# A change to a kernel

A Trainium2 kernel in Tile. Each change is traced through the code before it is run; then its result is given, and at the end why.

## The inputs

From the reference program:

~~~python
D_MODEL = 2048
BATCH = 1
SEQ = 256
DEPTH = 1
ML_HEADS = 8
ML_QK_DIM = D_MODEL // 2 // ML_HEADS
ML_V_DIM = D_MODEL // ML_HEADS
ML_QK_WIDTH = ML_HEADS * ML_QK_DIM
ML_WIDTH = ML_HEADS * ML_V_DIM
GATE_SOFTCAP = 15.0
DN_HEADS = 16
DN_HEAD_DIM = D_MODEL // DN_HEADS
DN_WIDTH = DN_HEADS * DN_HEAD_DIM
CONV_WIDTH = 4
CHUNK = 64
NORM_EPS = 1e-6
IN_SIZES = (ML_QK_WIDTH, ML_QK_WIDTH, ML_WIDTH, ML_WIDTH, ML_WIDTH, ML_HEADS, ML_HEADS,
            3 * DN_WIDTH, DN_WIDTH, DN_HEADS, DN_HEADS,
            D_MODEL, D_MODEL)
IN_DIM = sum(IN_SIZES)
OUT_DIM = ML_WIDTH + DN_WIDTH
MIX_WIDTH = D_MODEL
ATTN_HEAD_DIM = 64
ATTN_WIDTH = MIX_WIDTH // 2
ATTN_HEADS = ATTN_WIDTH // ATTN_HEAD_DIM
DILATION_PATTERNS = ((128, 1), (512, 4), (2048, 16))
QBLK = 128
GLA_WIDTH = MIX_WIDTH - ATTN_WIDTH
GLA_HEADS = 4
GLA_KEY_WIDTH = GLA_WIDTH // 2
GLA_HEAD_DK = GLA_KEY_WIDTH // GLA_HEADS
GLA_HEAD_DV = GLA_WIDTH // GLA_HEADS
GLA_GATE_RANK = 16
GLA_GATE_TAU = 16.0
def setup_inputs(seed=0):
    out = dict(first_inputs(seed))
    for name, value in second_inputs(seed + 1).items():
        if name != "x":
            out[name + "_2"] = value
    return out
def setup_inputs(seed=0):
    import zlib
    import numpy as np
    out = dict(_drawn_inputs(seed))
    spreads = {}
    factors = {'ml_i_bias': 46.945,
     'ml_norm_w': 6.756,
     'dn_norm_w': 3.417,
     'attn_norm_w_2': 3.099,
     'gla_gate_b_fwd_2': 4.585,
     'gla_gate_b_bwd_2': 4.789,
     'gla_norm_w_2': 6.306,
     'ffn_norm_w_2': 4.014,
     'final_norm_w_2': 7.942,
     'rel_bias_table_2': 2.883}
    for name, (base, spread) in spreads.items():
        noise = np.random.default_rng([zlib.crc32(name.encode()), seed]).standard_normal(out[name].shape)
        drawn = base * np.exp(spread * noise) if base else spread * noise
        out[name] = __import__('jax').numpy.asarray(drawn.astype(out[name].dtype))
    for name, factor in factors.items():
        out[name] = (out[name] * factor).astype(out[name].dtype)
    return out
~~~

## The kernel

This version passes the check below. Parts that the changes do not touch are left out, as marked.

~~~python
import math
from collections import deque
from contextlib import ExitStack
import numpy as np
import concourse.bass as bass
import concourse.tile as tile
from concourse import mybir
from concourse._compat import with_exitstack
F32 = mybir.dt.float32
F32R = mybir.dt.float32r
AF = mybir.ActivationFunctionType
ALU = mybir.AluOpType
AX = mybir.AxisListType
PSUM = bass.MemoryType.PSUM
DRAM = bass.MemoryType.DRAM
P = 128
D = 2048
S = 256
EPS = 1e-6
NEG = -1e30
MH, DH, AH, GH = 8, 16, 16, 4
HID = 5632
HALF = HID // 2
C_ID, C_TRIU, C_TRIL, C_MNEG, C_SEG, C_ONE = 0, 128, 256, 384, 512, 768
C_N = 770
V_NW, V_MLN, V_DNN, V_AN, V_GN, V_FN, V_GBF, V_GBB = 0, 16, 32, 33, 49, 57, 73, 77
V_N = 81
def _bucket(rel):
    nb = 16
    ret = np.where(rel > 0, nb, 0)
    n = np.abs(rel)
    me = nb // 2
    large = me + (np.log(np.maximum(n, 1) / me) / math.log(1024 / me) * (nb - me)).astype(np.int64)
    large = np.minimum(large, nb - 1)
    return ret + np.where(n < me, n, large)
# ... lines 36 to 51 left out
class Chunk:
    def __init__(self, src, width, nk, opnd, done, k0=0, narrow=False):
        self.src, self.width, self.nk, self.opnd, self.done, self.k0 = src, width, nk, opnd, done, k0
        self.narrow = narrow
        self.per = max(1, min(nk, 2048 // width))
        self.po = None
class Opnd:
    def __init__(self, n):
        self.t = [None] * n
        self.cols = [0] * n
    def ready(self, k):
        return self.cols[k] == 1
    def part(self, i, k, t):
        a, j = self.t[k][i], self.t[k][2]
        return a[:, j, :] if t is None else a[:, j, t * P:(t + 1) * P]
    def hi(self, k, t=None):
        return self.part(0, k, t)
    def lo(self, k, t=None):
        return self.part(1, k, t)
@with_exitstack
def kernel_body(ctx, tc, a, out, dbg=None):
    nc = tc.nc
    PE, V, A, G, SP = nc.tensor, nc.vector, nc.scalar, nc.gpsimd, nc.sync
    cst = ctx.enter_context(tc.tile_pool(name="cst", bufs=1))
    wp = ctx.enter_context(tc.tile_pool(name="wp", bufs=2))
    ap_ = ctx.enter_context(tc.tile_pool(name="act", bufs=1))
    pg = ctx.enter_context(tc.tile_pool(name="pg", bufs=21))
    hp_ = ctx.enter_context(tc.tile_pool(name="hp", bufs=4))
    mp = ctx.enter_context(tc.tile_pool(name="mp", bufs=4))
    vp = ctx.enter_context(tc.tile_pool(name="vp", bufs=2))
    sm = ctx.enter_context(tc.tile_pool(name="sm", bufs=2))
    pm = ctx.enter_context(tc.tile_pool(name="pm", bufs=4, space=PSUM))
    ps = ctx.enter_context(tc.tile_pool(name="ps", bufs=4, space=PSUM))
    dr = ctx.enter_context(tc.tile_pool(name="dr", bufs=1, space=DRAM))
    uid = [0]
    def nm(s):
        uid[0] += 1
        return f"{s}{uid[0]}"
    def page(dt=F32):
        return pg.tile([P, 1024], dt, tag="pg", name=nm("pg"))
    def half():
        return hp_.tile([P, 512], F32, tag="hp", name=nm("hp"))
    def m15():
        return mp.tile([P, 384], F32, tag="mp", name=nm("mp"))
    def bank():
        return ps.tile([P, 512], F32, tag="sp", name=nm("sp"))
    def small(n, tag, bufs=2, rows=P):
        return sm.tile([rows, n], F32, tag=tag, name=nm(tag), bufs=bufs)
    def v3(t, b):
        return t.rearrange("p (a b) -> p a b", b=b)
    def bc(x, n):
        return x.unsqueeze(2).to_broadcast([x.shape[0], x.shape[1], n])
    def mid(x, n):
        return x.unsqueeze(1).to_broadcast([x.shape[0], n, x.shape[1]])
    def mul(o, x, y):
        V.tensor_tensor(out=o, in0=x, in1=y, op=ALU.mult)
    def ts(o, x, s, op=ALU.mult):
        V.tensor_scalar(out=o, in0=x, scalar1=s, scalar2=None, op0=op)
    def ts2(o, x, s1, s2, op0, op1):
        V.tensor_scalar(out=o, in0=x, scalar1=s1, scalar2=s2, op0=op0, op1=op1)
    def stt(o, x, s, y, op0, op1):
        V.scalar_tensor_tensor(out=o, in0=x, scalar=s, in1=y, op0=op0, op1=op1)
    def act(o, x, f, **kw):
        A.activation(out=o, in_=x, func=f, **kw)
    def mm(o, l, r, start=True, stop=True):
        PE.matmul(o, l, r, start=start, stop=stop)
    con = cst.tile([P, C_N], F32, name="con")
    A.dma_start(out=con[:, :P], in_=a["consts"][:, :P])
# ... lines 120 to 124 left out
    one = con[:, C_ONE:C_ONE + 1]
    mhalf = cst.tile([P, 64], F32, name="mhalf")
    V.memset(mhalf, -0.5)
    def tr(o, x):
        n = x.shape[0]
        PE.transpose(o, x, ident[:n, :n])
    def rsq(o, x, n):
        G.tensor_tensor(out=o, in0=x, in1=mhalf[:x.shape[0], :n], op=ALU.pow)
    xv = a["x"].rearrange("b (t p) d -> p (b t) d", p=P)
    vr = cst.tile([P, 2, P], F32, name="vr")
    vm = cst.tile([V_N, P], F32, name="vm")
    cw = a["dn_conv_w"].rearrange("o j (b p) -> (o j b) p", p=P)
    def vec_load(nme, row, n):
        A.dma_start(out=vm[row:row + n, :], in_=a[nme].rearrange("o (k p) -> (o k) p", p=P))
    vec_load("norm_w", V_NW, 16)
    xin = [page() for _ in range(4)]
    def x_load(c):
        SP.dma_start(out=v3(xin[c], 512), in_=xv[:, :, c * 512:(c + 1) * 512])
    hb_ = cst.tile([P, 48], F32, name="hb_")
    def late_loads():
        for nme, row, n in (("ml_norm_w", V_MLN, 16), ("dn_norm_w", V_DNN, 1), ("attn_norm_w_2", V_AN, 16),
                            ("gla_norm_w_2", V_GN, 8), ("ffn_norm_w_2", V_FN, 16), ("gla_gate_b_fwd_2", V_GBF, 4),
                            ("gla_gate_b_bwd_2", V_GBB, 4)):
            vec_load(nme, row, n)
        A.dma_start(out=vr[:, 0, :], in_=cw[0:128])
        A.dma_start(out=vr[:64, 1, :], in_=cw[128:192])
        A.dma_start(out=con[:, P:], in_=a["consts"][:, P:])
        for nme, c0, n in (("ml_i_bias", 0, 8), ("ml_f_bias", 8, 8), ("dn_a_log", 16, 16), ("dn_dt_bias", 32, 16)):
            A.dma_start(out=hb_[:, c0:c0 + n], in_=a[nme].to_broadcast([P, n]))
    chunks = []
    pieces = []
    def add(ch):
        ci = len(chunks)
        chunks.append(ch)
        m = -(-ch.nk // ch.per)
        k = 0
        for i in range(m):
            n = (ch.nk - k + m - i - 1) // (m - i)
            pieces.append((ch, k, n))
            k += n
        return ci
    raw, split = {}, {}
    def load(i):
        if i >= len(pieces) or i in raw:
            return
        ch, k, n = pieces[i]
        w = wp.tile([P, 2048], F32, tag="wr", name=nm("wr"), bufs=3)
        wv = v3(w[:, :n * ch.width], ch.width)
        c = 0
        for src in ch.src:
            cw_ = src.shape[1]
            SP.dma_start(out=wv[:, :, c:c + cw_],
                         in_=src[(ch.k0 + k) * P:(ch.k0 + k + n) * P, :].rearrange("(k p) n -> p k n", p=P))
            c += cw_
        raw[i] = w
    def cut(i):
        if i >= len(pieces) or i in split:
            return
        ch, k, n = pieces[i]
        w = raw.pop(i)
        sz = n * ch.width
        h = wp.tile([P, 2048], F32R, tag="wh", name=nm("wh"))
        l = wp.tile([P, 2048], F32R, tag="wl", name=nm("wl"))
        A.copy(out=h[:, :sz], in_=w[:, :sz])
        V.tensor_tensor(out=l[:, :sz], in0=w[:, :sz], in1=h[:, :sz].bitcast(F32), op=ALU.subtract)
        split[i] = (v3(h[:, :sz], ch.width), v3(l[:, :sz], ch.width))
    sides = deque()
    def advance():
        for _ in range(len(sides)):
            g = sides.popleft()
            try:
                next(g)
                sides.append(g)
            except StopIteration:
                pass
    def run_stream():
        load(1)
        for i in range(len(pieces)):
            ch, k0, n = pieces[i]
            load(i + 2)
            cut(i)
            cut(i + 1)
            wh, wl = split.pop(i)
            if ch.po is None:
                ch.po = [pm.tile([P, 512], F32, tag="mm", name=nm("mm")) for _ in range(1 if ch.narrow else 2)]
            for j in range(n):
                k = k0 + j
                kk = ch.k0 + k
                while not ch.opnd.ready(kk):
                    assert sides, "operand never ready"
                    advance()
# ... lines 216 to 230 left out
            if k0 + n == ch.nk:
                g = ch.done(ch.po)
                if g is not None:
                    try:
                        next(g)
                        sides.append(g)
                    except StopIteration:
                        pass
        while sides:
            advance()
    def operand(nat, op, k0, kn, scale, hi, lo, j0=0):
        for j in range(0, kn, 2):
            b = bank()
            b3 = v3(b, S)
            w = min(2, kn - j)
            for q in range(w):
                for t in range(2):
                    tr(b3[:, q, t * P:(t + 1) * P], nat[:, t, (j + q) * P:(j + q + 1) * P])
            yield
            for q in range(w):
                h = hi[:, j0 + j + q, :]
                l = lo[:, j0 + j + q, :]
                sc = scale(j + q)
                if sc is None:
                    A.copy(out=h, in_=b3[:, q, :])
                    V.tensor_tensor(out=l, in0=b3[:, q, :], in1=h.bitcast(F32), op=ALU.subtract)
                else:
                    act(h, b3[:, q, :], AF.Copy, scale=sc)
                    stt(l, b3[:, q, :], sc, h.bitcast(F32), ALU.mult, ALU.subtract)
                op.t[k0 + j + q] = (hi, lo, j0 + j + q)
                op.cols[k0 + j + q] = 1
            yield
    vt = cst.tile([P, 192 + V_N], F32, name="vt")
    nwt = cst.tile([P, 16], F32, name="nwt")
    def conv_w(j, blk):
        return vt[:, j * 48 + blk:j * 48 + blk + 1]
    def vec(row):
        return vt[:, 192 + row:193 + row]
    def new_act():
        h = ap_.tile([P, 16, S], F32R, tag="ah", name=nm("ah"))
        l = ap_.tile([P, 16, S], F32R, tag="al", name=nm("al"))
        return h, l
# ... lines 273 to 283 left out
        V.tensor_copy(out=nwt, in_=b[:, 0:16])
# ... lines 285 to 291 left out
        V.tensor_copy(out=vt, in_=b[:, :192 + V_N])
# ... lines 293 to 296 left out
        V.tensor_reduce(out=ms, in_=v3(ssx, 4), axis=AX.X, op=ALU.add)
# ... lines 298 to 302 left out
    rstd = cst.tile([P, 2], F32, name="rstd")
    rstdh = cst.tile([P, 2], F32, name="rstdh")
    rstdq = cst.tile([P, 2], F32, name="rstdq")
    def evac(o, po, sc, w=512):
        act(o[:, 0, :], po[0][:, :w], AF.Copy, scale=sc[:, 0:1])
        ts(o[:, 1, :], po[1][:, :w], sc[:, 1:2])
# ... lines 309 to 313 left out
        V.reciprocal(out=d, in_=d)
# ... lines 315 to 321 left out
    beta = cst.tile([P, 32], F32, name="beta")
    ngam = cst.tile([P, 32], F32, name="ngam")
    egam = cst.tile([P, 32], F32, name="egam")
    kdec = cst.tile([P, 32], F32, name="kdec")
    gsc = dr.tile([32, P], F32, name="gsc")
    def turn(po, w, sc, o):
        x = m15()[:w, :S]
        A.copy(out=x, in_=po[0][:w, :S])
        yield
        b = bank()
        for t in range(2):
            tr(b[:, t * w:(t + 1) * w], x[:, t * P:(t + 1) * P])
        yield
        for t in range(2):
            ts(o[:, t, :], b[:, t * w:(t + 1) * w], sc[:, t:t + 1])
    def first_gates(po):
        n = cst.tile([P, 2, 48], F32, name="fg")
        yield from turn(po, 48, rstd, n)
        sides.append(ml_if(n[:, :, 32:48]))
        yield from dn_ba(n[:, :, 0:32])
    def dn_ba(n3):
# ... lines 343 to 346 left out
        V.reciprocal(out=beta, in_=e)
        x = small(32, "bax", 1)
        V.tensor_tensor(out=v3(x, 16), in0=n3[:, :, 16:32], in1=mid(hb_[:, 32:48], 2), op=ALU.add)
        ab = small(32, "baa", 1)
        act(ab, x, AF.Abs)
        act(ab, ab, AF.Exp, scale=-1.0)
# ... lines 353 to 362 left out
        b2 = bank()
# ... lines 364 to 367 left out
        V.tensor_tensor(out=kdec, in0=b2[:, 0:32], in1=ngam, op=ALU.add)
        act(kdec, kdec, AF.Exp)
        gm = small(32, "bagm", 1)
        V.tensor_copy(out=gm, in_=b[:, 0:32])
        yield
        b = bank()
        tr(b[:32, :P], gm)
        gt = small(P, "bagt", 1, rows=32)
        V.tensor_copy(out=gt, in_=b[:32, :P])
        SP.dma_start(out=gsc, in_=gt)
        yield
    def conv_chunk(po, blk, dst, key):
        n = page()
        n3 = v3(n, 512)
        evac(n3, po, rstd)
        yield
        c = page()
        c3 = v3(c, S)
        for hp in range(2):
            b = bank()
            b3 = v3(b, S)
            for q in range(2):
                for t in range(2):
                    tr(b3[:, q, t * P:(t + 1) * P], n3[:, t, (2 * hp + q) * P:(2 * hp + q + 1) * P])
            yield
            for q in range(2):
                h = 2 * hp + q
                act(c3[:, h, :], b3[:, q, :], AF.Copy, scale=conv_w(3, blk + h))
                for s in (1, 2, 3):
                    stt(c3[:, h, s:], b3[:, q, :S - s], conv_w(3 - s, blk + h), c3[:, h, s:], ALU.mult, ALU.add)
            yield
        th = page()
        act(th, c, AF.Tanh, scale=0.5)
        stt(c, th, 1.0, c, ALU.add, ALU.mult)
        dst[key] = c3
        yield
    opb = Opnd(16)
    def silu2(o, po, sch, w=512):
        for t in range(2):
            act(o[:, t, :], po[t][:, :w], AF.Tanh, scale=sch[:, t:t + 1])
        for t in range(2):
            stt(o[:, t, :], o[:, t, :], 1.0, po[t][:, :w], ALU.add, ALU.mult)
    def dn_z(po, st):
        z = page()
        z3 = v3(z, 512)
        silu2(z3, po, rstdh)
        st["z"] = z3
        yield
    def dn_group(g, st):
        gb = page()
        gb3 = v3(gb, P)
        src = bass.AP(tensor=gsc.tensor, offset=gsc[4 * g:4 * g + 1, :].offset, ap=[[0, P], [16 * P, 2], [1, 512]])
        G.dma_start(out=v3(gb, 512), in_=src)
        V.tensor_tensor(out=gb3, in0=gb3, in1=mid(mneg, 8), op=ALU.add)
        for u in range(8):
            col = (u // 4) * 16 + 4 * g + u % 4
            act(gb3[:, u, :], gb3[:, u, :], AF.Exp, bias=ngam[:, col:col + 1])
        while "k" not in st:
            yield
        kT = st["k"]
        lt = page()
        lt3 = v3(lt, P)
        for c in range(2):
            b = bank()
            for h in range(4):
                s = slice(c * P, (c + 1) * P)
                mm(v3(b, P)[:, h, :], kT[:, h, s], kT[:, h, s])
            yield
            mul(lt[:, c * 512:(c + 1) * 512], b, gb[:, c * 512:(c + 1) * 512])
        dg = page()
        mul(v3(dg, P), lt3, mid(ident, 8))
        n2 = small(16, "n2")
        V.tensor_reduce(out=n2[:, 8:16], in_=v3(dg, P), axis=AX.X, op=ALU.add)
        ts(n2[:, 8:16], n2[:, 8:16], 4 * EPS, ALU.add)
        rr = small(16, "rr")
        rsq(rr[:, 8:16], n2[:, 8:16], 8)
        yield
        cc = small(8, "cc")
        bt = beta.rearrange("p (c h) -> p c h", c=2)[:, :, 4 * g:4 * g + 4]
        mul(cc, rr[:, 8:16], rr[:, 8:16])
        mul(v3(cc, 4), v3(cc, 4), bt)
        ysc = small(8, "ysc")
        stt(ysc, n2[:, 8:16], 0.5, rr[:, 8:16], ALU.mult, ALU.mult)
        kd = kdec[:, 4 * g:4 * g + 4]
        mul(lt3, lt3, bc(cc, P))
        yield
        li = dr.tile([8, 4, 32, 32], F32, name=f"li{g}")
        xo = dr.tile([8, 4, 32, 32], F32, name=f"xo{g}")
        yo = dr.tile([8, 4, 32, 32], F32, name=f"yo{g}")
        for q in range(4):
            r = slice(32 * q, 32 * q + 32)
            G.dma_start(out=li[:, q, :, :].rearrange("u s t -> s u t"), in_=lt3[r, :, r])
        nb = page()[:32, :]
        n3 = v3(nb, 32)
        G.dma_start(out=nb, in_=li.rearrange("u q s t -> (u q) (s t)"))
        xb = page()[:32, :]
        x3 = v3(xb, 32)
# ... lines 465 to 468 left out
        G.memset(y, 0.0)
        x = half()
        xh3 = v3(x, 64)
        G.memset(x, 0.0)
        yield
        tp = page()[:32, :]
        for j in range(31):
            m_ = 31 - j
            t3 = tp[:, :m_ * (j + 1)].rearrange("p (a b) -> p a b", b=j + 1)
            mul(t3, n3[:, j, j + 1:32].unsqueeze(2).to_broadcast([32, m_, j + 1]),
                x3[:, j, 0:j + 1].unsqueeze(1).to_broadcast([32, m_, j + 1]))
            V.tensor_tensor(out=x3[:, j + 1:32, 0:j + 1], in0=x3[:, j + 1:32, 0:j + 1], in1=t3, op=ALU.subtract)
            if j % 4 == 3:
                yield
        V.tensor_copy(out=v3(tp, 32), in_=x3.rearrange("p a b -> p b a"))
        G.dma_start(out=xo.rearrange("u q s t -> (u q) (s t)"), in_=xb)
        G.dma_start(out=yo.rearrange("u q s t -> (u q) (s t)"), in_=tp)
        for q in range(4):
            r = slice(32 * q, 32 * q + 32)
            if q < 3:
                G.dma_start(out=xh3[r, :, 32 * (q % 2):32 * (q % 2) + 32], in_=xo[:, q, :, :].rearrange("u s t -> s u t"))
            G.dma_start(out=y3[r, :, r], in_=yo[:, q, :, :].rearrange("u s t -> s u t"))
        while "q" not in st:
            yield
        qT = st["q"]
        sq = page()
        act(sq, qT.rearrange("p a b -> p (a b)"), AF.Square)
        yield
        b = bank()
        sq3 = v3(sq, S)
        for c in range(2):
            for h in range(4):
                mm(b[:, c * 4 + h:c * 4 + h + 1], sq3[:, h, c * P:(c + 1) * P], one)
        yield
        ts(n2[:, 0:8], b[:, 0:8], 4 * EPS, ALU.add)
        rsq(rr[:, 0:8], n2[:, 0:8], 8)
        ke = page()
        ke3 = v3(ke, P)
        for c in range(2):
            b = bank()
            for h in range(4):
                s = slice(c * P, (c + 1) * P)
                mm(v3(b, P)[:, h, :], kT[:, h, s], qT[:, h, s])
            yield
            mul(ke[:, c * 512:(c + 1) * 512], b, gb[:, c * 512:(c + 1) * 512])
        m = half()
        m3 = v3(m, 64)
        def tile_mm(o, l, r_, row, col):
            PE.matmul(o, l, r_, start=True, stop=True, tile_position=(row, col))
        b = bank()
        for u in range(8):
# ... lines 520 to 526 left out
        b2 = bank()
# ... lines 528 to 540 left out
        V.tensor_copy(out=m[64:128, :], in_=b[64:128, :])
# ... lines 542 to 561 left out
        kn = half()
        b3 = bank()
# ... lines 564 to 575 left out
        A.copy(out=s1, in_=b)
# ... lines 577 to 581 left out
        A.copy(out=o[:, 0:512], in_=b0)
# ... lines 583 to 589 left out
        V.tensor_tensor(out=yy[:, 512:], in0=yy[:, 512:], in1=tmp, op=ALU.subtract)
# ... lines 591 to 606 left out
        V.tensor_tensor(out=o[:, 512:], in0=o[:, 512:], in1=b, op=ALU.add)
        sq = page()
        act(sq, o, AF.Square)
        so = small(8, "so")
        V.tensor_reduce(out=so, in_=v3(sq, P), axis=AX.X, op=ALU.add)
# ... lines 612 to 627 left out
        hi, lo = page(F32R), page(F32R)
        yield from operand(v3(o, 512), opb, 4 * g, 4, lambda j: vec(V_DNN), v3(hi, S), v3(lo, S))
    opa = Opnd(16)
    mem_ = cst.tile([P, 16], F32, name="mem_")
    aco = cst.tile([P, 16], F32, name="aco")
    msc = dr.tile([8, S], F32, name="msc")
    def ml_if(src):
        n = small(32, "if", 1)
        n3 = v3(n, 16)
        yield
        V.tensor_tensor(out=n3, in0=src, in1=mid(hb_[:, 0:16], 2), op=ALU.add)
        act(n, n, AF.Tanh, scale=1.0 / 15)
# ... lines 640 to 643 left out
        act(x, x, AF.Exp, scale=-1.0)
# ... lines 645 to 648 left out
        bi = bank()
# ... lines 650 to 658 left out
        V.tensor_copy(out=lf, in_=bf[:8, :S])
        V.tensor_tensor_scan(out=ff, data0=lf, data1=lf, initial=0.0, op0=ALU.add, op1=ALU.bypass)
        V.tensor_tensor(out=aa, in0=bi[:8, :S], in1=ff, op=ALU.subtract)
        V.tensor_tensor_scan(out=gg, data0=aa, data1=aa, initial=0.0, op0=ALU.max, op1=ALU.max)
        V.tensor_tensor(out=ff, in0=ff, in1=gg, op=ALU.add)
        ts(gg, gg, -1.0)
        SP.dma_start(out=msc, in_=gg)
# ... lines 666 to 671 left out
        V.tensor_copy(out=aco, in_=b[:, 0:16])
        act(mem_, b[:, 16:32], AF.Exp, scale=-1.0)
        yield
    def to_T(po, sc, dst, key):
        n = page()
        n3 = v3(n, 512)
        evac(n3, po, sc)
        yield
        c = page()
        c3 = v3(c, S)
        for hp in range(2):
            b = bank()
            b3 = v3(b, S)
            for q in range(2):
                for t in range(2):
                    tr(b3[:, q, t * P:(t + 1) * P], n3[:, t, (2 * hp + q) * P:(2 * hp + q + 1) * P])
            yield
            if hp:
                V.tensor_copy(out=c[:, 512:], in_=b)
            else:
                A.copy(out=c[:, :512], in_=b)
        dst[key] = c3
        yield
    def ml_v(po, st):
        x = vp.tile([P, 4, 257], F32, tag="vx", name=nm("vx"))
        for t in range(2):
            o = x[:, 2 * t:2 * t + 2, 0:256]
            if t:
                ts(o, v3(po[t], 256), rstd[:, t:t + 1])
            else:
                act(o, v3(po[t], 256), AF.Copy, scale=rstd[:, t:t + 1])
        V.memset(x[:, :, 256:257], 1.0)
        st["v"] = x
        yield
    def ml_o(po, st):
        o = page()
        o3 = v3(o, 512)
        for t in range(2):
            act(o3[:, t, :], po[t], AF.Tanh, scale=rstdh[:, t:t + 1])
        st["o"] = o
        yield
    def ml_z(po, st):
        z = page()
        silu2(v3(z, 512), po, rstdh)
        o = st["o"]
        stt(z, o, 1.0, z, ALU.add, ALU.mult)
        st["g"] = z
        yield
# ... lines 720 to 723 left out
        gb = gst["gb"]
# ... lines 725 to 761 left out
        V.tensor_tensor(out=v3(den, 2), in0=v3(den, 2), in1=v3(mem_, 8)[:, :, 2 * p:2 * p + 2], op=ALU.max)
        V.reciprocal(out=den, in_=den)
# ... lines 764 to 781 left out
        hi, lo = page(F32R), page(F32R)
# ... lines 783 to 785 left out
    hw = [None] * 4
    ssh = cst.tile([P, 8], F32, name="ssh")
    ssw = cst.tile([P, 8], F32, name="ssw")
    rf = cst.tile([P, 2], F32, name="rf")
    p2 = cst.tile([P, 2], F32, name="p2")
    p2h = cst.tile([P, 2], F32, name="p2h")
    p2a = cst.tile([P, 2], F32, name="p2a")
    p2g = cst.tile([P, 2], F32, name="p2g")
    st_y = {"n": 0}
    def y_gate(po, key, st):
        t_ = page()
        for t in range(2):
            act(v3(t_, 512)[:, t, :], po[t], AF.Tanh, scale=rstdh[:, t:t + 1])
        st[key] = t_
        yield
    def y_b(po, n, st):
        xr = page()
        G.dma_start(out=v3(xr, 512), in_=xv[:, :, n * 512:(n + 1) * 512])
        fb = half()
        G.dma_start(out=fb, in_=a["final_norm_w"].unsqueeze(0)[:, n * 512:(n + 1) * 512].to_broadcast([P, 512]))
        g = v3(st["gb"], 512)
        for t in range(2):
            stt(g[:, t, :], g[:, t, :], 1.0, po[t], ALU.add, ALU.mult)
        st["x"], st["fb"] = xr, fb
        yield
    def y_a(po, n, st):
# ... lines 812 to 815 left out
        ga, gb, xr, fb = st["ga"], st["gb"], st["x"], st["fb"]
        V.tensor_tensor(out=ga, in0=ga, in1=gb, op=ALU.add)
# ... lines 818 to 824 left out
        hw[n] = h
# ... lines 826 to 850 left out
        yield from operand(v3(h, 512), op2, 4 * n, 4, lambda j: vec(V_AN + 4 * n + j), act2["t"][0], act2["t"][1], 4 * n)
    def y_gate_last(po, key, st):
        yield from y_gate(po, key, st)
        st_y["gates"] = True
    opm = Opnd(16)
    zsc = dr.tile([16, 512], F32, name="zsc")
    def bias_rows():
        oh = hp_.tile([32, 512], F32, tag="hp", name="oh")
        lc = hp_.tile([16, 512], F32, tag="hp", name="lc")
        tb = small(16, "tb", 1, rows=32)
        G.dma_start(out=oh, in_=a["tables"][0:32, :])
        G.dma_start(out=lc, in_=a["tables"][32:48, :])
        G.dma_start(out=tb, in_=a["rel_bias_table_2"])
# ... lines 864 to 867 left out
        V.tensor_tensor(out=lc, in0=b[:16, :], in1=lc, op=ALU.add)
        G.dma_start(out=zsc, in_=lc)
        yield
    def at_v(po, dst, key):
        n = page()
        evac(v3(n, 512), po, p2)
        dst[key] = v3(n, 512)
        yield
    def at_group(g, st):
        while "v" not in st or "k" not in st or "q" not in st:
            yield
        q, k, v = st["q"], st["k"], st["v"]
        o = page()
        o4 = o.rearrange("p (t h d) -> p t h d", t=2, h=8)
        for h in range(8):
            head = 8 * g + h
            bi = m15()
            z = zsc[head:head + 1, :]
            G.dma_start(out=bi, in_=bass.AP(tensor=z.tensor, offset=z.offset, ap=[[1, P], [1, 384]]))
            r = slice(64 * (h % 2), 64 * (h % 2) + 64)
            b = bank()
            for i in range(2):
                t = 1 - i
                mm(b[:, i * S:(i + 1) * S], q[r, h // 2, t * P:(t + 1) * P], k[r, h // 2, :])
            yield
            s = half()
            ov = bass.AP(tensor=bi.tensor, offset=bi.offset + 383, ap=[list(bi.ap[0]), [-P, 2], [-1, S]])
            V.tensor_tensor(out=v3(s, S), in0=v3(b, S), in1=ov, op=ALU.add)
            mx = small(2, "mx")
            V.tensor_reduce(out=mx, in_=v3(s, S), axis=AX.X, op=ALU.max, negate=True)
            if h % 2 == 0:
                sums = small(4, "sums")
            for i in range(2):
                t = 1 - i
                c = (h % 2) + 2 * t
                act(s[:, i * S:(i + 1) * S], s[:, i * S:(i + 1) * S], AF.Exp, bias=mx[:, i:i + 1],
                    accum_out=sums[:, c:c + 1])
            yield
            b = bank()
            b3 = v3(b, S)
            for i in range(2):
                t = 1 - i
                for kt in range(2):
                    tr(b3[:, kt, t * P:(t + 1) * P], s[:, i * S + kt * P:i * S + (kt + 1) * P])
            yield
            pt = half()
            A.copy(out=pt, in_=b)
            yield
            if h % 2 == 0:
                bo = bank()
                bo4 = bo[:, 0:256].rearrange("p (t h d) -> p t h d", t=2, h=2)
            for t in range(2):
                for kt in range(2):
                    mm(bo4[:, t, h % 2, :], v3(pt, S)[:, kt, t * P:(t + 1) * P], v[:, kt, h * 64:(h + 1) * 64],
                       start=(kt == 0), stop=(kt == 1))
            if h % 2 == 1:
                yield
                V.reciprocal(out=sums, in_=sums)
                for t in range(2):
                    mul(o4[:, t, h - 1:h + 1, :], bo4[:, t, :, :], bc(sums[:, 2 * t:2 * t + 2], 64))
        if dbg is not None and "at" in dbg:
            G.dma_start(out=dbg["at"].rearrange("(t p) d -> p t d", p=P)[:, :, g * 512:(g + 1) * 512], in_=v3(o, 512))
        yield
        hi, lo = page(F32R), page(F32R)
        yield from operand(v3(o, 512), opm, 4 * g, 4, lambda j: None, v3(hi, S), v3(lo, S))
    gst = {}
    def gla_lr(po):
        n = small(64, "glr", 1)
        n3 = v3(n, 32)
        yield from turn(po, 32, p2, n3)
        gw = page()[:16, :]
        for i, nme in enumerate(("gla_gate_w_fwd_2", "gla_gate_w_bwd_2")):
            G.dma_start(out=gw[:, i * 512:(i + 1) * 512], in_=a[nme].rearrange("o r c -> (o r) c"))
        yield
        lr = []
        for i in range(2):
            b = bank()
            for t in range(2):
                tr(b[:16, t * P:(t + 1) * P], n3[:, t, i * 16:(i + 1) * 16])
            l_ = m15()[:16, :S]
            V.tensor_copy(out=l_, in_=b[:16, :S])
            lr.append(l_)
        yield
        gst["G"] = []
        for i in range(2):
            x = page()
            e = page()
            for hp in range(2):
                b = bank()
                for q in range(2):
                    h = 2 * hp + q
                    mm(b[:, q * S:(q + 1) * S], gw[:, i * 512 + h * P:i * 512 + (h + 1) * P], lr[i])
                yield
                for q in range(2):
                    h = 2 * hp + q
                    act(x[:, h * S:(h + 1) * S], b[:, q * S:(q + 1) * S], AF.Identity,
                        bias=vec((V_GBB if i else V_GBF) + h))
            act(e, x, AF.Abs)
            act(e, e, AF.Exp, scale=-1.0)
            act(e, e, AF.Ln, bias=1.0)
            stt(x, x, 0.0, e, ALU.min, ALU.subtract)
            yield
            for h in range(4):
                s_ = slice(h * S, (h + 1) * S)
                if i:
                    r0, r1 = e[:, s_], x[:, s_]
                    V.tensor_tensor_scan(out=r0[:, ::-1], data0=seg, data1=r1[:, ::-1], initial=0.0,
                                         op0=ALU.mult, op1=ALU.add)
                else:
                    V.tensor_tensor_scan(out=e[:, s_], data0=seg, data1=x[:, s_], initial=0.0,
                                         op0=ALU.mult, op1=ALU.add)
            gst["G"].append(v3(e, S))
            yield
    def gla_v(po, i):
        n = page()
        evac(v3(n, 512), po, p2)
        gst[f"v{i}"] = n
        yield
# ... lines 986 to 1061 left out
    def gla_r(po, i):
        s = page()
        s3 = v3(s, 512)
        silu2(s3, po, p2h)
        while "f" not in gst:
            yield
        f = gst["f"]
        o = v3(gst["o"][i], 512)
        for t in range(2):
            for q in range(2):
                c = slice(q * 256, (q + 1) * 256)
                stt(o[:, t, c], o[:, t, c], f[:, t * 4 + 2 * i + q:t * 4 + 2 * i + q + 1], s3[:, t, c], ALU.mult, ALU.mult)
        if dbg is not None and "gl" in dbg:
            G.dma_start(out=dbg["gl"].rearrange("(t p) d -> p t d", p=P)[:, :, i * 512:(i + 1) * 512], in_=o)
        yield
        hi, lo = page(F32R), page(F32R)
        yield from operand(o, opm, 8 + 4 * i, 4, lambda j: vec(V_GN + 4 * i + j), v3(hi, S), v3(lo, S))
    op3 = Opnd(16)
    act3 = {}
    ss3 = cst.tile([P, 8], F32, name="ss3")
    r3 = cst.tile([P, 2], F32, name="r3")
    r3h = cst.tile([P, 2], F32, name="r3h")
    sc3 = cst.tile([P, 2], F32, name="sc3")
# ... lines 1085 to 1106 left out
    gate = {}
    def ff_gate(po, key, w):
        s = page()
        s3 = v3(s[:, :2 * w], w)
        silu2(s3, po, r3h, w)
        gate[key] = s3
        yield
    def ff_up(po, key, w, hf, k0):
        s3 = gate.pop(key)
        for t in range(2):
            stt(s3[:, t, :], po[t][:, :w], sc3[:, t:t + 1], s3[:, t, :], ALU.mult, ALU.mult)
        yield
        hi, lo = page(F32R), page(F32R)
        yield from operand(s3, opf[hf], k0, w // P, lambda j: None, v3(hi, S), v3(lo, S))
    ss4 = cst.tile([P, 8], F32, name="ss4")
    fin = {}
    def ff_down(po, n, hf):
# ... lines 1124 to 1127 left out
        if hf == 1:
            jk = half()
            for t in range(2):
                act(jk, h[:, t, :], AF.Square, accum_out=ss4[:, t * 4 + n:t * 4 + n + 1])
            if n % 2 == 0:
                fin["p"] = page()
            fb = fin["p"][:, (n % 2) * 512:(n % 2) * 512 + 512]
            G.dma_start(out=fb, in_=a["final_norm_w_2"].unsqueeze(0)[:, n * 512:(n + 1) * 512].to_broadcast([P, 512]))
            fin[n] = fb
            if n == 3:
                m_ = small(2, "ms2")
                V.tensor_reduce(out=m_, in_=v3(ss4, 4), axis=AX.X, op=ALU.add)
                ts2(m_, m_, 1.0 / D, EPS, ALU.mult, ALU.add)
                r4 = small(2, "r4")
                rsq(r4, m_, 2)
                ov = out.rearrange("b (t p) d -> p (b t) d", p=P)
                for q in range(4):
                    hq = v3(hw[q], 512)
                    for t in range(2):
                        stt(hq[:, t, :], hq[:, t, :], r4[:, t:t + 1], fin[q], ALU.mult, ALU.mult)
                    SP.dma_start(out=ov[:, :, q * 512:(q + 1) * 512], in_=hq)
    w1 = a["w_in"].rearrange("o k n -> (o k) n")
    wo = a["w_out"].rearrange("o k n -> (o k) n")
    w2 = a["w_in_2"].rearrange("o k n -> (o k) n")
# ... lines 1152 to 1155 left out
    def with_side(gen, *more):
        def done(po):
            for m_ in more:
                sides.append(m_)
            return gen(po)
        return done
    def c1(col, done, w=512):
        add(Chunk([w1[:, col:col + w]], w, 16, op1, done))
    for g in range(4):
        st = {}
        base = 8208 + 512 * g
        if g == 0:
            add(Chunk([w1[:, 16400:16432], w1[:, 8192:8208]], 48, 16, op1, first_gates, narrow=True))
        c1(base, lambda po, st=st, g=g: (sides.append(dn_group(g, st)), conv_chunk(po, 4 * g, st, "q"))[1])
        c1(base + 2048, lambda po, st=st, g=g: conv_chunk(po, 16 + 4 * g, st, "k"))
        c1(base + 4096, lambda po, st=st, g=g: conv_chunk(po, 32 + 4 * g, st, "v"))
        c1(base + 6144, lambda po, st=st: dn_z(po, st))
    for G4 in range(2):
        gs = {}
        def ml_q(po, gs=gs, G4=G4):
            gb = page()
            gs["gb"] = gb
            src = bass.AP(tensor=msc.tensor, offset=msc[4 * G4:4 * G4 + 1, :].offset, ap=[[0, P], [1, 1024]])
            G.dma_start(out=gb, in_=src)
            return to_T(po, rstdq, gs, "q")
# ... lines 1181 to 1187 left out
    for n in range(4):
        st = {}
# ... lines 1190 to 1193 left out
        add(Chunk([wo[0:2048, c]], 512, 16, opa, lambda po, st=st, n=n: y_a(po, n, st)))
    def c2(col, done, w=512):
        add(Chunk([w2[:, col:col + w]], w, 16, op2, done))
    c2(3072, lambda po: (sides.append(bias_rows()), to_T(po, p2g, gst, "q"))[1])
    c2(3584, lambda po: to_T(po, p2, gst, "k"))
    add(Chunk([w2[:, 6144:6176]], 32, 16, op2, gla_lr, narrow=True))
    c2(4096, lambda po: gla_v(po, 0))
    c2(4608, lambda po: (sides.append(gla_heads()), gla_v(po, 1))[1])
    for g in range(2):
        st = {}
        c2(512 * g, lambda po, st=st: to_T(po, p2a, st, "q"))
        c2(1024 + 512 * g, lambda po, st=st: to_T(po, p2, st, "k"))
        c2(2048 + 512 * g, lambda po, st=st, g=g: (sides.append(at_group(g, st)), at_v(po, st, "v"))[1])
    for i in range(2):
        c2(5120 + 512 * i, lambda po, i=i: gla_r(po, i))
    for n in range(4):
        add(Chunk([wo2[:, n * 512:(n + 1) * 512]], 512, 16, opm, lambda po, n=n: mix_out(po, n)))
    for hf in range(2):
        off = 0
# ... lines 1213 to 1223 left out
_INS = ["x", "norm_w", "w_in", "ml_i_bias", "ml_f_bias", "ml_norm_w", "dn_conv_w", "dn_a_log", "dn_dt_bias",
# ... lines 1225 to 1227 left out
def kernel(**inputs):
# ... lines 1229 to 1236 left out
    for key, arr in arrays.items():
        args[key[3:-5]] = nc.dram_tensor(key, arr.shape, mybir.dt.from_np(arr.dtype), kind="ExternalInput").ap()
    out = nc.dram_tensor("out_0_dram", (1, S, D), F32, kind="ExternalOutput").ap()
    with tile.TileContext(nc) as tc:
        kernel_body(tc, args, out)
    r = run_bass_kernel_spmd(nc, [arrays], core_ids=[0])
    return r.results[0]["out_0_dram"]
~~~

## The check

Each version is built for the chip and then run in the instruction-level simulator with its race detector on. The run must end, and the outputs must be finite and agree with the reference within bounds. A version can fail by a data race, a semaphore race, a deadlock, NaN or inf, wrong values, a read of memory that it has not written, or a refusal by the build. The simulator fills memory that was never written with NaN and refuses most reads of bytes that still belong to an earlier tile. Tile gives a tile its slot at its first write; tiles of one tag take their slots in the order in which the code first writes them, while other ready work may be reordered; a deadlock over slots is found when the kernel is built.

## Change 1, to the kernel above

~~~diff
--- before.py
+++ after.py
@@ -18,6 +18,9 @@
 S = 256
 EPS = 1e-6
 NEG = -1e30
+WD = 4
+HP = 200
+JY = 1
 MH, DH, AH, GH = 8, 16, 16, 4
 HID = 5632
 HALF = HID // 2
@@ -189,6 +192,9 @@
         V.tensor_tensor(out=l[:, :sz], in0=w[:, :sz], in1=h[:, :sz].bitcast(F32), op=ALU.subtract)
         split[i] = (v3(h[:, :sz], ch.width), v3(l[:, :sz], ch.width))
     sides = deque()
+    def wait(n):
+        for _ in range(n):
+            yield
     def advance():
         for _ in range(len(sides)):
             g = sides.popleft()
@@ -202,8 +208,9 @@
         for i in range(len(pieces)):
             ch, k0, n = pieces[i]
             load(i + 2)
-            cut(i)
-            cut(i + 1)
+            with tc.high_priority(offset=HP):
+                cut(i)
+                cut(i + 1)
             wh, wl = split.pop(i)
             if ch.po is None:
                 ch.po = [pm.tile([P, 512], F32, tag="mm", name=nm("mm")) for _ in range(1 if ch.narrow else 2)]
@@ -232,7 +239,8 @@
                 g = ch.done(ch.po)
                 if g is not None:
                     try:
-                        next(g)
+                        with tc.high_priority(offset=HP):
+                            next(g)
                         sides.append(g)
                     except StopIteration:
                         pass
@@ -375,12 +383,14 @@
         gt = small(P, "bagt", 1, rows=32)
         V.tensor_copy(out=gt, in_=b[:32, :P])
         SP.dma_start(out=gsc, in_=gt)
+        done.add("dn")
         yield
     def conv_chunk(po, blk, dst, key):
         n = page()
         n3 = v3(n, 512)
         evac(n3, po, rstd)
         yield
+        dst[key + "n"] = True
         c = page()
         c3 = v3(c, S)
         for hp in range(2):
@@ -413,7 +423,26 @@
         silu2(z3, po, rstdh)
         st["z"] = z3
         yield
+    done = set()
     def dn_group(g, st):
+        while "dn" not in done or "q" not in st:
+            yield
+        qT = st["q"]
+        sq = page()
+        act(sq, qT.rearrange("p a b -> p (a b)"), AF.Square)
+        yield
+        b = bank()
+        sq3 = v3(sq, S)
+        for c in range(2):
+            for h in range(4):
+                mm(b[:, c * 4 + h:c * 4 + h + 1], sq3[:, h, c * P:(c + 1) * P], one)
+        yield
+        n2 = small(16, "n2")
+        rr = small(16, "rr")
+        ts(n2[:, 0:8], b[:, 0:8], 4 * EPS, ALU.add)
+        rsq(rr[:, 0:8], n2[:, 0:8], 8)
+        while "kn" not in st:
+            yield
         gb = page()
         gb3 = v3(gb, P)
         src = bass.AP(tensor=gsc.tensor, offset=gsc[4 * g:4 * g + 1, :].offset, ap=[[0, P], [16 * P, 2], [1, 512]])
@@ -422,6 +451,8 @@
         for u in range(8):
             col = (u // 4) * 16 + 4 * g + u % 4
             act(gb3[:, u, :], gb3[:, u, :], AF.Exp, bias=ngam[:, col:col + 1])
+            if u % 4 == 3:
+                yield
         while "k" not in st:
             yield
         kT = st["k"]
@@ -436,10 +467,8 @@
             mul(lt[:, c * 512:(c + 1) * 512], b, gb[:, c * 512:(c + 1) * 512])
         dg = page()
         mul(v3(dg, P), lt3, mid(ident, 8))
-        n2 = small(16, "n2")
         V.tensor_reduce(out=n2[:, 8:16], in_=v3(dg, P), axis=AX.X, op=ALU.add)
         ts(n2[:, 8:16], n2[:, 8:16], 4 * EPS, ALU.add)
-        rr = small(16, "rr")
         rsq(rr[:, 8:16], n2[:, 8:16], 8)
         yield
         cc = small(8, "cc")
@@ -451,6 +480,14 @@
         kd = kdec[:, 4 * g:4 * g + 4]
         mul(lt3, lt3, bc(cc, P))
         yield
+        ke, ke3 = gb, gb3
+        for c in range(2):
+            b = bank()
+            for h in range(4):
+                s = slice(c * P, (c + 1) * P)
+                mm(v3(b, P)[:, h, :], kT[:, h, s], qT[:, h, s])
+            yield
+            mul(ke[:, c * 512:(c + 1) * 512], b, gb[:, c * 512:(c + 1) * 512])
         li = dr.tile([8, 4, 32, 32], F32, name=f"li{g}")
         xo = dr.tile([8, 4, 32, 32], F32, name=f"xo{g}")
         yo = dr.tile([8, 4, 32, 32], F32, name=f"yo{g}")
@@ -470,47 +507,25 @@
         x = half()
         xh3 = v3(x, 64)
         G.memset(x, 0.0)
-        yield
-        tp = page()[:32, :]
+        yield from wait(WD)
+        tp = m15()[:32, :]
         for j in range(31):
             m_ = 31 - j
             t3 = tp[:, :m_ * (j + 1)].rearrange("p (a b) -> p a b", b=j + 1)
             mul(t3, n3[:, j, j + 1:32].unsqueeze(2).to_broadcast([32, m_, j + 1]),
                 x3[:, j, 0:j + 1].unsqueeze(1).to_broadcast([32, m_, j + 1]))
             V.tensor_tensor(out=x3[:, j + 1:32, 0:j + 1], in0=x3[:, j + 1:32, 0:j + 1], in1=t3, op=ALU.subtract)
-            if j % 4 == 3:
+            if j % JY == JY - 1:
                 yield
-        V.tensor_copy(out=v3(tp, 32), in_=x3.rearrange("p a b -> p b a"))
+        V.tensor_copy(out=n3, in_=x3.rearrange("p a b -> p b a"))
         G.dma_start(out=xo.rearrange("u q s t -> (u q) (s t)"), in_=xb)
-        G.dma_start(out=yo.rearrange("u q s t -> (u q) (s t)"), in_=tp)
+        G.dma_start(out=yo.rearrange("u q s t -> (u q) (s t)"), in_=nb)
         for q in range(4):
             r = slice(32 * q, 32 * q + 32)
             if q < 3:
                 G.dma_start(out=xh3[r, :, 32 * (q % 2):32 * (q % 2) + 32], in_=xo[:, q, :, :].rearrange("u s t -> s u t"))
             G.dma_start(out=y3[r, :, r], in_=yo[:, q, :, :].rearrange("u s t -> s u t"))
-        while "q" not in st:
-            yield
-        qT = st["q"]
-        sq = page()
-        act(sq, qT.rearrange("p a b -> p (a b)"), AF.Square)
-        yield
-        b = bank()
-        sq3 = v3(sq, S)
-        for c in range(2):
-            for h in range(4):
-                mm(b[:, c * 4 + h:c * 4 + h + 1], sq3[:, h, c * P:(c + 1) * P], one)
-        yield
-        ts(n2[:, 0:8], b[:, 0:8], 4 * EPS, ALU.add)
-        rsq(rr[:, 0:8], n2[:, 0:8], 8)
-        ke = page()
-        ke3 = v3(ke, P)
-        for c in range(2):
-            b = bank()
-            for h in range(4):
-                s = slice(c * P, (c + 1) * P)
-                mm(v3(b, P)[:, h, :], kT[:, h, s], qT[:, h, s])
-            yield
-            mul(ke[:, c * 512:(c + 1) * 512], b, gb[:, c * 512:(c + 1) * 512])
+        yield from wait(WD)
         m = half()
         m3 = v3(m, 64)
         def tile_mm(o, l, r_, row, col):
@@ -877,59 +892,57 @@
         while "v" not in st or "k" not in st or "q" not in st:
             yield
         q, k, v = st["q"], st["k"], st["v"]
-        o = page()
-        o4 = o.rearrange("p (t h d) -> p t h d", t=2, h=8)
-        for h in range(8):
-            head = 8 * g + h
-            bi = m15()
-            z = zsc[head:head + 1, :]
-            G.dma_start(out=bi, in_=bass.AP(tensor=z.tensor, offset=z.offset, ap=[[1, P], [1, 384]]))
-            r = slice(64 * (h % 2), 64 * (h % 2) + 64)
+        hi, lo = page(F32R), page(F32R)
+        hi3, lo3 = v3(hi, S), v3(lo, S)
+        for b2 in range(4):
+            sums = small(4, "sums")
+            pts = []
+            for h in range(2):
+                head = 8 * g + 2 * b2 + h
+                bi = m15()
+                z = zsc[head:head + 1, :]
+                G.dma_start(out=bi, in_=bass.AP(tensor=z.tensor, offset=z.offset, ap=[[1, P], [1, 384]]))
+                r = slice(64 * h, 64 * h + 64)
+                b = bank()
+                for i in range(2):
+                    t = 1 - i
+                    mm(b[:, i * S:(i + 1) * S], q[r, b2, t * P:(t + 1) * P], k[r, b2, :])
+                yield
+                s = half()
+                ov = bass.AP(tensor=bi.tensor, offset=bi.offset + 383, ap=[list(bi.ap[0]), [-P, 2], [-1, S]])
+                V.tensor_tensor(out=v3(s, S), in0=v3(b, S), in1=ov, op=ALU.add)
+                mx = small(2, "mx")
+                V.tensor_reduce(out=mx, in_=v3(s, S), axis=AX.X, op=ALU.max, negate=True)
+                for i in range(2):
+                    act(s[:, i * S:(i + 1) * S], s[:, i * S:(i + 1) * S], AF.Exp, bias=mx[:, i:i + 1],
+                        accum_out=sums[:, 2 * h + i:2 * h + i + 1])
+                yield
+                V.reciprocal(out=sums[:, 2 * h:2 * h + 2], in_=sums[:, 2 * h:2 * h + 2])
+                for i in range(2):
+                    ts(s[:, i * S:(i + 1) * S], s[:, i * S:(i + 1) * S], sums[:, 2 * h + i:2 * h + i + 1])
+                b = bank()
+                b3 = v3(b, S)
+                for i in range(2):
+                    t = 1 - i
+                    for kt in range(2):
+                        tr(b3[:, kt, t * P:(t + 1) * P], s[:, i * S + kt * P:i * S + (kt + 1) * P])
+                yield
+                pt = half()
+                A.copy(out=pt, in_=b)
+                pts.append(v3(pt, S))
+                yield
             b = bank()
-            for i in range(2):
-                t = 1 - i
-                mm(b[:, i * S:(i + 1) * S], q[r, h // 2, t * P:(t + 1) * P], k[r, h // 2, :])
-            yield
-            s = half()
-            ov = bass.AP(tensor=bi.tensor, offset=bi.offset + 383, ap=[list(bi.ap[0]), [-P, 2], [-1, S]])
-            V.tensor_tensor(out=v3(s, S), in0=v3(b, S), in1=ov, op=ALU.add)
-            mx = small(2, "mx")
-            V.tensor_reduce(out=mx, in_=v3(s, S), axis=AX.X, op=ALU.max, negate=True)
-            if h % 2 == 0:
-                sums = small(4, "sums")
-            for i in range(2):
-                t = 1 - i
-                c = (h % 2) + 2 * t
-                act(s[:, i * S:(i + 1) * S], s[:, i * S:(i + 1) * S], AF.Exp, bias=mx[:, i:i + 1],
-                    accum_out=sums[:, c:c + 1])
-            yield
-            b = bank()
-            b3 = v3(b, S)
-            for i in range(2):
-                t = 1 - i
-                for kt in range(2):
-                    tr(b3[:, kt, t * P:(t + 1) * P], s[:, i * S + kt * P:i * S + (kt + 1) * P])
-            yield
-            pt = half()
-            A.copy(out=pt, in_=b)
-            yield
-            if h % 2 == 0:
-                bo = bank()
-                bo4 = bo[:, 0:256].rearrange("p (t h d) -> p t h d", t=2, h=2)
-            for t in range(2):
-                for kt in range(2):
-                    mm(bo4[:, t, h % 2, :], v3(pt, S)[:, kt, t * P:(t + 1) * P], v[:, kt, h * 64:(h + 1) * 64],
-                       start=(kt == 0), stop=(kt == 1))
-            if h % 2 == 1:
-                yield
-                V.reciprocal(out=sums, in_=sums)
-                for t in range(2):
-                    mul(o4[:, t, h - 1:h + 1, :], bo4[:, t, :, :], bc(sums[:, 2 * t:2 * t + 2], 64))
-        if dbg is not None and "at" in dbg:
-            G.dma_start(out=dbg["at"].rearrange("(t p) d -> p t d", p=P)[:, :, g * 512:(g + 1) * 512], in_=v3(o, 512))
-        yield
-        hi, lo = page(F32R), page(F32R)
-        yield from operand(v3(o, 512), opm, 4 * g, 4, lambda j: None, v3(hi, S), v3(lo, S))
+            for kt in range(2):
+                for h in range(2):
+                    c = 64 * h
+                    PE.matmul(b[c:c + 64, :S], v[:, kt, (2 * b2 + h) * 64:(2 * b2 + h + 1) * 64], pts[h][:, kt, :],
+                              start=(kt == 0), stop=(kt == 1), tile_position=(0, c))
+            yield
+            A.copy(out=hi3[:, b2, :], in_=b[:, :S])
+            V.tensor_tensor(out=lo3[:, b2, :], in0=b[:, :S], in1=hi3[:, b2, :].bitcast(F32), op=ALU.subtract)
+            opm.t[4 * g + b2] = (hi3, lo3, b2)
+            opm.cols[4 * g + b2] = 1
+            yield
     gst = {}
     def gla_lr(po):
         n = small(64, "glr", 1)
@@ -1129,23 +1142,28 @@
             jk = half()
             for t in range(2):
                 act(jk, h[:, t, :], AF.Square, accum_out=ss4[:, t * 4 + n:t * 4 + n + 1])
-            if n % 2 == 0:
-                fin["p"] = page()
-            fb = fin["p"][:, (n % 2) * 512:(n % 2) * 512 + 512]
+            fb = half()
             G.dma_start(out=fb, in_=a["final_norm_w_2"].unsqueeze(0)[:, n * 512:(n + 1) * 512].to_broadcast([P, 512]))
-            fin[n] = fb
-            if n == 3:
-                m_ = small(2, "ms2")
-                V.tensor_reduce(out=m_, in_=v3(ss4, 4), axis=AX.X, op=ALU.add)
-                ts2(m_, m_, 1.0 / D, EPS, ALU.mult, ALU.add)
-                r4 = small(2, "r4")
-                rsq(r4, m_, 2)
-                ov = out.rearrange("b (t p) d -> p (b t) d", p=P)
-                for q in range(4):
-                    hq = v3(hw[q], 512)
-                    for t in range(2):
-                        stt(hq[:, t, :], hq[:, t, :], r4[:, t:t + 1], fin[q], ALU.mult, ALU.mult)
-                    SP.dma_start(out=ov[:, :, q * 512:(q + 1) * 512], in_=hq)
+            if n < 3:
+                yield
+                mul(h, h, mid(fb, 2))
+                return
+            m_ = small(2, "ms2")
+            V.tensor_reduce(out=m_, in_=v3(ss4, 4), axis=AX.X, op=ALU.add)
+            ts2(m_, m_, 1.0 / D, EPS, ALU.mult, ALU.add)
+            r4 = small(2, "r4")
+            rsq(r4, m_, 2)
+            ov = out.rearrange("b (t p) d -> p (b t) d", p=P)
+            for q in range(4):
+                hq = v3(hw[q], 512)
+                for t in range(2):
+                    if q == 3:
+                        stt(hq[:, t, :], hq[:, t, :], r4[:, t:t + 1], fb, ALU.mult, ALU.mult)
+                    elif t == 0 and q != 1:
+                        act(hq[:, t, :], hq[:, t, :], AF.Copy, scale=r4[:, t:t + 1])
+                    else:
+                        ts(hq[:, t, :], hq[:, t, :], r4[:, t:t + 1])
+                    (SP if t else A).dma_start(out=ov[:, t, q * 512:(q + 1) * 512], in_=hq[:, t, :])
     w1 = a["w_in"].rearrange("o k n -> (o k) n")
     wo = a["w_out"].rearrange("o k n -> (o k) n")
     w2 = a["w_in_2"].rearrange("o k n -> (o k) n")
@@ -1164,9 +1182,9 @@
     for g in range(4):
         st = {}
         base = 8208 + 512 * g
+        c1(base, lambda po, st=st, g=g: (sides.append(dn_group(g, st)), conv_chunk(po, 4 * g, st, "q"))[1])
         if g == 0:
             add(Chunk([w1[:, 16400:16432], w1[:, 8192:8208]], 48, 16, op1, first_gates, narrow=True))
-        c1(base, lambda po, st=st, g=g: (sides.append(dn_group(g, st)), conv_chunk(po, 4 * g, st, "q"))[1])
         c1(base + 2048, lambda po, st=st, g=g: conv_chunk(po, 16 + 4 * g, st, "k"))
         c1(base + 4096, lambda po, st=st, g=g: conv_chunk(po, 32 + 4 * g, st, "v"))
         c1(base + 6144, lambda po, st=st: dn_z(po, st))
@@ -1201,9 +1219,9 @@
     c2(4608, lambda po: (sides.append(gla_heads()), gla_v(po, 1))[1])
     for g in range(2):
         st = {}
+        c2(2048 + 512 * g, lambda po, st=st, g=g: (sides.append(at_group(g, st)), at_v(po, st, "v"))[1])
         c2(512 * g, lambda po, st=st: to_T(po, p2a, st, "q"))
         c2(1024 + 512 * g, lambda po, st=st: to_T(po, p2, st, "k"))
-        c2(2048 + 512 * g, lambda po, st=st, g=g: (sides.append(at_group(g, st)), at_v(po, st, "v"))[1])
     for i in range(2):
         c2(5120 + 512 * i, lambda po, i=i: gla_r(po, i))
     for n in range(4):
@@ -1237,7 +1255,7 @@
     for key, arr in arrays.items():
         args[key[3:-5]] = nc.dram_tensor(key, arr.shape, mybir.dt.from_np(arr.dtype), kind="ExternalInput").ap()
     out = nc.dram_tensor("out_0_dram", (1, S, D), F32, kind="ExternalOutput").ap()
-    with tile.TileContext(nc) as tc:
+    with tile.TileContext(nc, schedule_with_timeline_sim=True) as tc:
         kernel_body(tc, args, out)
     r = run_bass_kernel_spmd(nc, [arrays], core_ids=[0])
     return r.results[0]["out_0_dram"]
~~~

### Trace

1. Hunks in the diff's order.
- Constants `WD`, `HP`, `JY`: numbers only.
- `wait(n)`: a generator of bare yields.
- `run_stream`: `cut` and the first `next(g)` run under `tc.high_priority`; tags `wr`, `wh`, `wl` and whatever `done` allocates.
- `dn_ba`: adds "dn" to the set `done`.
- `conv_chunk`: sets `dst[key + "n"]`.
- `dn_group`: q norm moved first; new waits; `ke` now aliases `gb`; `tp` moves from tag `pg` to `mp`; the transposed inverse goes into `nb`; more yields.
- `at_group`: normalises before the transposes, forms the transposed output by column-tiled matmuls, and writes `hi`/`lo` directly.
- `ff_down`: gains a yield and a return for n<3, weight in tag `hp`, output DMA per `t`.
- Chunk order: q before the gates; attention v before q and k.
- `TileContext` gets a scheduling option.

2. Does raising the priority of `cut` break the slots? `cut(i)` and `cut(i+1)` are written in the same order as before. `wh` has 2 slots, and pieces i and i+1 fill both; piece i's matmuls precede piece i+2's first write in the code. Slots of one tag go in code order, so priority cannot give piece i+2 a slot before piece i+1. This closes. A `StopIteration` raised inside the `with` still reaches the `except`, if the context manager follows the ordinary Python protocol.

3. Who writes `done` before it is read? `done = set()` runs in `kernel_body` before any generator starts; `dn_ba` resolves it by closure when it runs. The `done` inside `with_side` and the `c1` parameter are other scopes. `done.add("dn")` follows `SP.dma_start(out=gsc, in_=gt)`, and `beta`, `ngam`, `kdec` are written earlier in `dn_ba`. So `while "dn" not in done or "q" not in st` places the read of `gsc` after its write in the trace, although the gates chunk now follows q for g=0. This closes on that `while`.

4. Does q as the first chunk read `rstd` too early? `evac(n3, po, rstd)` now runs at once after the first 16 operand blocks, while `first_gates` had two yields before using `rstd`. The writer of `rstd` is in `startup`, partly left out, and so is the rest of `run_stream`, so how many advances fall between is not printed. It stays an unresolved risk, not a finding.

5. The q norm. `sq3[:, h, c*P:(c+1)*P]` against `one` gives columns c*4+h of `b`, 0 to 7, each a single start/stop matmul. `n2[:, 0:8]` and `rr[:, 0:8]` are filled there; columns 8:16 are filled from `dg` later. Same tile, disjoint columns, each written before its read. Tags `n2` and `rr` have 2 slots, so two groups may be live. A third group's first write comes two full groups of four 16-block chunks later. The number of yields in one group is about 31 for the loop, 8 for the two waits and some tens more. Whether two groups suffice depends on the advance rate, in the left-out part of `run_stream`. The printed lines show no third holder.

6. `ke, ke3 = gb, gb3`. `lt` takes `gb` at both c before this. Then `mul(ke[:, c*512:...], b, gb[...])` reads and writes the same addresses with the same pattern, one PSUM input and one SBUF input; VectorE allows one PSUM tensor input. c=0 touches 0:512 and c=1 touches 512:1024, so no half is multiplied twice. No printed line reads the plain `gb` afterwards; the later middle of `dn_group` is left out.

7. `tp = m15()[:32, :]` has 384 columns. Use is (31-j)(j+1): j=0 gives 31, j=15 gives 256, j=30 gives 31. The maximum is 256, so it fits. The full 1024-column copy no longer uses `tp`: `V.tensor_copy(out=n3, in_=x3...)` writes all 32x32 of `nb`, after the last VectorE read of `n3` in the trace. The DMA to `yo` then reads `nb`, ordered by Tile's dependency. Each `mul` into `t3` is read by the next subtract before the next overwrite. With `JY = 1`, `j % 1 == 0` yields every trip. This closes.

8. Pages. `dn_group` loses the separate `ke` and `tp` pages, but holds `nb`, `xb`, `y`, `lt` and `gb` for more advances, while the next group brings its own q, k, v and z pages. `at_group` loses `o`. `ff_down` loses `fin["p"]`. The total cannot be formed without the left-out lines; the change removes pages but lengthens lives against 21 slots.

9. `at_group`, first trip g=0, b2=0. `sums` columns are 2h+i: 0,1 for h=0 and 2,3 for h=1. Each pair is written by `accum_out` before `V.reciprocal(out=sums[:, 2*h:2*h+2], ...)`, so no unwritten column is read. `ts` scales query rows of `s` by their own reciprocal; `i` means query tile 1-i in both exp and transpose, so the pairing holds. The transposes fill all four 128-column quarters of `b`, and `pt` is [key, kt, query].

10. The output matmul. lhsT is `v[:, kt, 64 columns]`, K=128, M=64, N=256; output `b[c:c+64, :S]`, c=0 or 64. Is the interleaving kt outer, h inner a danger to accumulation? The order is h0 start, h1 start, h0 add, h1 add. The Trainium skill's PSUM page says that a first matmul clears the bits over the bank only in the 32-partition quadrants it writes, and that groups in different quadrants are independent. c=0 owns quadrants 0 and 1, c=64 owns 2 and 3, so h1's start leaves h0's bits alone. The same page lets different column tiles write one bank at once; the hazard is for different row tiles, and both use row 0. The position matches the output's start partition. This closes.

11. Layout. Partition 64h+d of block b2 is feature (2*b2+h)*64+d, token on the free axis: exactly what `operand` made from block j of the old `o`. Last trip g=1, b2=3 sets `opm.t[7]`. `hi3` is rounded by ScalarE into F32R and `lo3` is `b` minus that, as `operand` does; both are traced before `cols = 1`. PSUM reads by ScalarE and VectorE of one bank are serialised by Tile.

12. Tag `hp` in attention: live tiles are `pt` of h=0, then `s` of h=1, then `pt` of h=1 after the last read of that `s`. That is 2 across the yields, 4 even if both groups overlap, within 4 slots. Column heads `q[r, b2, ...]` equal the old `h // 2`. With v first, the `while` still waits for all three keys.

13. `ff_down`. For n<3 the squares into `ss4` precede `mul(h, h, mid(fb, 2))`; [P,2,512] matches. For n=3 `stt` applies `fb` to q=3 only, the others get only `r4`, so each quarter gets its weight once. The old `fin[q]` gave the same product. Must the n=2 `mul` be traced before n=3's scaling? It needs one advance during the last chunk; that call is in the left-out part of `run_stream`. DMA pieces `ov[:, t, ...]` cover both t for four q, disjoint, issued from SP and ACT, and each waits for its scaled half. As a generator it needs its caller to return it; those lines are left out. For hf=0 the first `next(g)` runs it to its yield after the additions, and a later advance ends it.

14. Weighing. No printed line yields a fault certain on any schedule. What remains is slot pressure from longer-lived groups (a build deadlock), the early use of `rstd` and the order of the n=2 `mul` before n=3's scaling, all hanging on unseen lines. The riskiest new access is the pair of interleaved accumulations in one bank, closed by the disjoint quadrants of `b[c:c + 64, :S]`. The forecast is a pass, with a deadlock over slots the likeliest miss.

Verdict before the run: it passes the check (chance of passing: 73 in 100).

### Result

The version passed the check.

## Why change 1 passed

A near version produced NaN or inf:

~~~text
NonfiniteError: gsc_112 has 131072 nan elements, 100%
~~~

From that version to this one (the hunks that bear on the fault; 12 others are left out):

~~~diff
--- before.py
+++ after.py
@@ -376,4 +384,5 @@
         V.tensor_copy(out=gt, in_=b[:32, :P])
         SP.dma_start(out=gsc, in_=gt)
+        done.add("dn")
         yield
     def conv_chunk(po, blk, dst, key):
@@ -414,5 +424,24 @@
         st["z"] = z3
         yield
+    done = set()
     def dn_group(g, st):
+        while "dn" not in done or "q" not in st:
+            yield
+        qT = st["q"]
+        sq = page()
+        act(sq, qT.rearrange("p a b -> p (a b)"), AF.Square)
+        yield
+        b = bank()
+        sq3 = v3(sq, S)
+        for c in range(2):
+            for h in range(4):
+                mm(b[:, c * 4 + h:c * 4 + h + 1], sq3[:, h, c * P:(c + 1) * P], one)
+        yield
+        n2 = small(16, "n2")
+        rr = small(16, "rr")
+        ts(n2[:, 0:8], b[:, 0:8], 4 * EPS, ALU.add)
+        rsq(rr[:, 0:8], n2[:, 0:8], 8)
+        while "kn" not in st:
+            yield
         gb = page()
         gb3 = v3(gb, P)
~~~

The riskiest place is the order of the `gsc` write and its read. The q chunk for g=0 now stands before the gates chunk, and its callback appends `dn_group` to `sides`. So `dn_group` can be advanced before `dn_ba` has issued `SP.dma_start(out=gsc, in_=gt)`. Tile derives dependencies from accesses in code order, so a read issued before any write has no producer to wait for.

The near version has no such guard: its `dn_group` opens directly with `gb = page()` and the `gsc` load. Its message gives 131072 NaN elements, 100%. `gsc` holds only 32 × 128 = 4096 elements, but the broadcast read `[[0, P], [16 * P, 2], [1, 512]]` covers 128 × 2 × 512 = 131072. The count therefore fits that load reading a buffer never written; the message names `gsc`, the exact load is inferred.

This version keeps it right with `while "dn" not in done or "q" not in st`, paired with `done.add("dn")` placed after the write. That also puts the `ngam` and `kdec` uses after `dn_ba`. The starting kernel had no flag: the gates chunk came first, so `dn_ba` could advance during the q chunk. On a chip the unguarded load would take stale DRAM bytes (not run).

The trace in hindsight. Step 3 decided it: it names the flag, the `gsc` write before it and the gates chunk now following q. Step 14 picked the interleaved accumulations as the riskiest new access, while the near run shows that the `gsc` order was the easier one to lose.

The pass settles, for this build and simulator, the doubts on `rstd` (step 4), slots (steps 5, 8, 12) and the n=2 `mul` before the final scaling (step 13). Steps 4, 5, 8 and 13 rested on left-out lines of `startup`, `run_stream`, `dn_group` and `ff_down`; step 3's claim on where `ngam` is written did too.

To carry over. When chunks that start side generators are reordered, check for each buffer such a generator reads that its write is issued earlier in code order, for example by an explicit flag, and do not rely on the old chunk order; Tile orders a read only after writes already issued.
